# A change to a kernel

A Trainium2 kernel in raw Bass for eight cores. Each change is traced through the code before it is run; then its result is given, and at the end why.

## The reference

~~~python
import jax, jax.numpy as jnp
from jax import lax
import numpy as np
D_MODEL = 1024
BATCH = 8
SEQ = 4096
DEPTH = 4
DEC_BATCH = 32
DEC_SEQ = 32
PAST_LEN = 4096
CHUNK = 64
N_MIXERS = 3
EXPAND = 2
D_INNER = EXPAND * D_MODEL
POOL_WINDOWS = (2, 4, 8, 16)
N_POOL_GROUPS = len(POOL_WINDOWS)
POOL_GROUP = D_INNER // N_POOL_GROUPS
POOL_HIST = max(POOL_WINDOWS) - 1
CONV_WIDTH = 31
CONV_HIST = CONV_WIDTH - 1
SGU_CHUNK = 128
SGU_HEADS = 4
SGU_HEAD_DIM = D_INNER // SGU_HEADS
RMS_EPS = 1e-6
LN_EPS = 1e-5
N_POOL = (DEPTH + 2) // 3
N_CONV = (DEPTH + 1) // 3
N_SGU = DEPTH // 3
kernel_name = 'hybrid_pool_conv_sgu_streaming_step'
def rmsnorm(x, g):
    xf = x.astype(jnp.float32)
    y = xf * lax.rsqrt(jnp.mean(xf * xf, axis=-1, keepdims=True) + RMS_EPS)
    return (y * g.astype(jnp.float32)).astype(x.dtype)
def layernorm(x, g, b):
    xf = x.astype(jnp.float32)
    mu = jnp.mean(xf, axis=-1, keepdims=True)
    var = jnp.mean(jnp.square(xf - mu), axis=-1, keepdims=True)
    y = (xf - mu) * lax.rsqrt(var + LN_EPS) * g.astype(jnp.float32) + b.astype(jnp.float32)
    return y.astype(x.dtype)
def pool_mixer(u, hist, offset, w_grp, scale):
    B, T, E = u.shape
    h = jnp.concatenate([hist.astype(u.dtype), u], axis=1).astype(jnp.float32)
    cs = jnp.concatenate([jnp.zeros_like(h[:, :1]), jnp.cumsum(h, axis=1)], axis=1)
    pos = offset + jnp.arange(T)
    means = []
    for g, w in enumerate(POOL_WINDOWS):
        c0, c1 = g * POOL_GROUP, (g + 1) * POOL_GROUP
        s = cs[:, POOL_HIST + 1:, c0:c1] - cs[:, POOL_HIST + 1 - w:POOL_HIST + 1 - w + T, c0:c1]
        cnt = jnp.minimum(pos + 1, w).astype(jnp.float32)[None, :, None]
        means.append(s / cnt)
    d = (jnp.concatenate(means, axis=-1) - u.astype(jnp.float32)).astype(u.dtype)
    d = d.reshape(B, T, N_POOL_GROUPS, POOL_GROUP)
    y = jnp.einsum('btgc,gcd->btgd', d, w_grp).reshape(B, T, E) * scale
    return y, h[:, -POOL_HIST:].astype(u.dtype)
def conv_mixer(a, hist, w, b, ng, nb):
    h = jnp.concatenate([hist.astype(a.dtype), a], axis=1)
    y = lax.conv_general_dilated(h, w[:, None, :], window_strides=(1,), padding='VALID',
                                 dimension_numbers=('NWC', 'WIO', 'NWC'),
                                 feature_group_count=D_INNER) + b
    y = jax.nn.silu(layernorm(y, ng, nb))
    return y, h[:, -CONV_HIST:]
def sgu_mixer(u, v, ws, bs, ng, nb):
    B, T, E = u.shape
    L = min(T, SGU_CHUNK)
    n = T // L
    vn = layernorm(v, ng, nb)
    mask = jnp.tril(jnp.ones((L, L), dtype=bool))
    wl = ws[:, :L, :L]
    wm = jnp.where(mask[None], wl, jnp.zeros_like(wl))
    vc = vn.reshape(B, n, L, SGU_HEADS, SGU_HEAD_DIM)
    s = jnp.einsum('hij,bnjhc->bnihc', wm, vc) + jnp.transpose(bs[:, :L])[:, :, None]
    y = u * s.reshape(B, T, E)
    return y, vn[:, -L:]
def run_trunk(x, pool_hist, conv_hist, offset, norm_g, pool_in_w, pool_w, pool_scale, pool_out_w,
              conv_in_w, conv_w, conv_b, conv_norm_g, conv_norm_b, conv_out_w,
              sgu_in_w, sgu_norm_g, sgu_norm_b, sgu_w, sgu_b, sgu_out_w, final_g):
    new_pool, new_conv, new_sgu = [], [], []
    for i in range(DEPTH):
        kind, j = i % N_MIXERS, i // N_MIXERS
        h = rmsnorm(x, norm_g[i])
        if kind == 0:
            p = h @ pool_in_w[j]
            u, z = p[..., :D_INNER], p[..., D_INNER:]
            y, st = pool_mixer(u, pool_hist[j], offset, pool_w[j], pool_scale[j])
            out = (y * jax.nn.silu(z)) @ pool_out_w[j]
            new_pool.append(st)
        elif kind == 1:
            p = h @ conv_in_w[j]
            a, gl, z = p[..., :D_INNER], p[..., D_INNER:2 * D_INNER], p[..., 2 * D_INNER:]
            y, st = conv_mixer(a * jax.nn.sigmoid(gl), conv_hist[j], conv_w[j], conv_b[j],
                               conv_norm_g[j], conv_norm_b[j])
            out = (y * jax.nn.silu(z)) @ conv_out_w[j]
            new_conv.append(st)
        else:
            p = h @ sgu_in_w[j]
            u, v, z = p[..., :D_INNER], p[..., D_INNER:2 * D_INNER], p[..., 2 * D_INNER:]
            y, st = sgu_mixer(u, v, sgu_w[j], sgu_b[j], sgu_norm_g[j], sgu_norm_b[j])
            out = (y * jax.nn.silu(z)) @ sgu_out_w[j]
            new_sgu.append(st)
        x = x + out
    return rmsnorm(x, final_g), jnp.stack(new_pool), jnp.stack(new_conv), jnp.stack(new_sgu)
def setup_inputs(seed: int = 0) -> dict:
    key = jax.random.key(seed)
    ks = jax.random.split(key, 24)
    nrm = jax.random.normal
    f32 = jnp.float32
    D, E = D_MODEL, D_INNER
    return {
        'x_prompt': nrm(ks[0], (BATCH, SEQ, D), f32),
        'x_sample': nrm(ks[1], (DEC_BATCH, DEC_SEQ, D), f32),
        'state_pool': nrm(ks[2], (N_POOL, DEC_BATCH, POOL_HIST, E), f32),
        'state_conv': 0.5 * nrm(ks[3], (N_CONV, DEC_BATCH, CONV_HIST, E), f32),
        'norm_g': 1.0 + 0.02 * nrm(ks[4], (DEPTH, D), f32),
        'pool_in_w': nrm(ks[5], (N_POOL, D, 2 * E), f32) * D ** -0.5,
        'pool_w': nrm(ks[6], (N_POOL, N_POOL_GROUPS, POOL_GROUP, POOL_GROUP), f32) * POOL_GROUP ** -0.5,
        'pool_scale': 1.0 + 0.02 * nrm(ks[7], (N_POOL, E), f32),
        'pool_out_w': nrm(ks[8], (N_POOL, E, D), f32) * E ** -0.5,
        'conv_in_w': nrm(ks[9], (N_CONV, D, 3 * E), f32) * D ** -0.5,
        'conv_w': nrm(ks[10], (N_CONV, CONV_WIDTH, E), f32) * CONV_WIDTH ** -0.5,
        'conv_b': 0.02 * nrm(ks[11], (N_CONV, E), f32),
        'conv_norm_g': 1.0 + 0.02 * nrm(ks[12], (N_CONV, E), f32),
        'conv_norm_b': 0.02 * nrm(ks[13], (N_CONV, E), f32),
        'conv_out_w': nrm(ks[14], (N_CONV, E, D), f32) * E ** -0.5,
        'sgu_in_w': nrm(ks[15], (N_SGU, D, 3 * E), f32) * D ** -0.5,
        'sgu_norm_g': 1.0 + 0.02 * nrm(ks[16], (N_SGU, E), f32),
        'sgu_norm_b': 0.02 * nrm(ks[17], (N_SGU, E), f32),
        'sgu_w': nrm(ks[18], (N_SGU, SGU_HEADS, SGU_CHUNK, SGU_CHUNK), f32) * SGU_CHUNK ** -0.5,
        'sgu_b': 1.0 + 0.02 * nrm(ks[19], (N_SGU, SGU_HEADS, SGU_CHUNK), f32),
        'sgu_out_w': nrm(ks[20], (N_SGU, E, D), f32) * E ** -0.5,
        'final_g': 1.0 + 0.02 * nrm(ks[21], (D,), f32),
    }
def reference(x_prompt, x_sample, state_pool, state_conv, norm_g, pool_in_w, pool_w, pool_scale, pool_out_w,
              conv_in_w, conv_w, conv_b, conv_norm_g, conv_norm_b, conv_out_w,
              sgu_in_w, sgu_norm_g, sgu_norm_b, sgu_w, sgu_b, sgu_out_w, final_g):
    b_p = x_prompt.shape[0]
    zero_pool = jnp.zeros((N_POOL, b_p, POOL_HIST, D_INNER), x_prompt.dtype)
    zero_conv = jnp.zeros((N_CONV, b_p, CONV_HIST, D_INNER), x_prompt.dtype)
    y_prompt, new_pool_prompt, new_conv_prompt, new_sgu_prompt = run_trunk(
        x_prompt, zero_pool, zero_conv, 0, norm_g, pool_in_w, pool_w, pool_scale, pool_out_w,
        conv_in_w, conv_w, conv_b, conv_norm_g, conv_norm_b, conv_out_w,
        sgu_in_w, sgu_norm_g, sgu_norm_b, sgu_w, sgu_b, sgu_out_w, final_g)
    y_sample, new_pool_sample, new_conv_sample, new_sgu_sample = run_trunk(
        x_sample, state_pool, state_conv, PAST_LEN, norm_g, pool_in_w, pool_w, pool_scale, pool_out_w,
        conv_in_w, conv_w, conv_b, conv_norm_g, conv_norm_b, conv_out_w,
        sgu_in_w, sgu_norm_g, sgu_norm_b, sgu_w, sgu_b, sgu_out_w, final_g)
    return (y_prompt, y_sample, new_pool_prompt, new_pool_sample, new_conv_prompt, new_conv_sample, new_sgu_prompt, new_sgu_sample)
~~~

## The kernel

This version passes the check below. Parts that the changes do not touch are left out, as marked.

~~~python
import numpy as np
from contextlib import ExitStack
import concourse.bass as bass
import concourse.mybir as mybir
from concourse.bass_utils import run_bass_kernel_spmd
F32 = mybir.dt.float32
BF16 = mybir.dt.bfloat16
ALU = mybir.AluOpType
AF = mybir.ActivationFunctionType
D = 1024
E = 2048
SEQ = 4096
NCORE = 8
NSAMP = 4
SLEN = 32
TP = 512
NG = SEQ // TP
NCH = 120
NSLOT = 9
PF = 6
# ... lines 21 to 33 stand in the diff
B_SGG = 0
B_SGB = B_SGG + 2048
B_BSB = B_SGB + 2048
# ... lines 37 to 45 stand in the diff
    def __init__(self):
        self.ops = []
        self.last_w = {}
        self.readers = {}
        self.dcount = {}
        self.tag = None
    def add(self, eng, fn, reads=(), writes=(), dkey=None, ndma=1):
        op = Op()
        op.eng, op.fn, op.mark, op.markno, op.dkey, op.dval = eng, fn, False, 0, dkey, 0
        op.idx = len(self.ops)
        op.tag = self.tag
        deps = set()
        for k in reads:
            w = self.last_w.get(k)
            if w is not None:
                deps.add(w)
        for k in writes:
            w = self.last_w.get(k)
            if w is not None:
                deps.add(w)
            for r in self.readers.get(k, ()):
                deps.add(r)
        wset = set(writes)
        for k in writes:
            self.last_w[k] = op
            self.readers[k] = []
        for k in reads:
            if k not in wset:
                self.readers.setdefault(k, []).append(op)
        deps.discard(op)
        op.deps = deps
        if dkey is not None:
            self.dcount[dkey] = self.dcount.get(dkey, 0) + ndma
            op.dval = 16 * self.dcount[dkey]
        self.ops.append(op)
        return op
def build_program(depth=4, ngroups=NG):
    nc = bass.Bass("TRN2", target_bir_lowering=False)
    S = Sched()
    def dram(name, shape, dt, kind):
        return nc.dram_tensor(name, shape, dt, kind=kind).ap()
    xT = dram("xT", [8, 128, SEQ + NSAMP * SLEN], F32, "ExternalInput")
    wst = dram("wst", [NCH, 128, 2048], F32, "ExternalInput")
    params = dram("params", [128, NPAR], F32, "ExternalInput")
    bcin = dram("bcin", [128, NBC], F32, "ExternalInput")
    sgwT = dram("sgwT", [128, 4, 128], F32, "ExternalInput")
    stpool = dram("stpool", [2, NSAMP, 128, 240], F32, "ExternalInput")
    stconv = dram("stconv", [NSAMP, 128, 480], F32, "ExternalInput")
    yT = dram("yT", [8, 128, SEQ + NSAMP * SLEN], F32, "ExternalOutput")
    o_poolp = dram("o_poolp", [2, 128, 240], F32, "ExternalOutput")
    o_pools = dram("o_pools", [2, NSAMP, 128, 240], F32, "ExternalOutput")
    o_convp = dram("o_convp", [128, 480], F32, "ExternalOutput")
    o_convs = dram("o_convs", [NSAMP, 128, 480], F32, "ExternalOutput")
# ... lines 99 to 105 stand in the diff
    ps = es.enter_context(nc.psum_tensor("ps", [128, 4096], F32))
    x = sb("x", [128, 8, 544], F32)
    h = sb("h", [128, 8, 544], BF16)
    ym = sb("ym", [128, 16, 544], BF16)
    big = sb("big", [128, 16, BIGW], F32)
    slots = sb("slots", [128, NSLOT, 2048], BF16)
    stg = sb("stg", [128, 2, 2048], F32)
    par = sb("par", [128, NPAR], F32)
    bc = sb("bc", [128, NBC], F32)
    sgw32 = sb("sgw32", [128, 4, 128], F32)
    wmT = sb("wmT", [128, 4, 128], BF16)
    ones_d = sb("ones_d", [128, 128], BF16)
    ones_e = sb("ones_e", [128, 128], BF16)
    epsb = sb("epsb", [128, 2], F32)
    pool_hp = sb("pool_hp", [128, 2, 16, 15], F32)
    conv_hp = sb("conv_hp", [128, 16, 30], F32)
    st_pool = sb("st_pool", [128, 2, 240], F32)
# ... lines 123 to 146 stand in the diff
    assert tuple(vrawB.shape) == (128, 2048), vrawB.shape
    mv = sb("mv", [128, 2, 4], F32)
    state = {"tile": 0, "loaded": 0, "par": 0, "fine": 0}
    def next_tile(G):
        n = len(G["tiles"])
        t = state["tile"] % n
        state["tile"] = (t + 1) % n
        return G["tiles"][t]
    def psap(tile, bi, n, p0=0, p1=128, off=0):
        b = tile[bi]
        return ps[p0:p1, b * 512 + off: b * 512 + off + n]
    def PK(tile):
        return [("psb", b) for b in tile]
    def gstruct(g):
        even = (g % 2 == 0)
        if even:
            return dict(T=544, segs=[(0, 512), (512, 32)], blocks=[(0, 272), (272, 272)], s=g // 2,
                        tiles=[(0, 1), (2, 3), (4, 5)], aux=(6, 7), xi=0, g=g)
        return dict(T=512, segs=[(0, 512)], blocks=[(0, 512)], s=None,
                    tiles=[(b,) for b in range(7)], aux=(7,), xi=(1 if PINGPONG else 0), g=g)
# ... lines 167 to 172 left out
    def pieces(G, c0, n, H):
        out = []
        for si, (s0, sn) in enumerate(G["segs"]):
            lo, hi = max(c0, s0), min(c0 + n, s0 + sn)
            if lo < hi:
                seqoff = H + (0 if si == 0 else 512 + H) + (lo - s0)
                cloff = (0 if si == 0 else 512 + H) + (lo - s0)
                out.append((lo, hi - lo, seqoff, cloff))
        return out
    def issue_load(gi):
# ... lines 183 to 185 left out
        if grp == 0:
            st = gi % 2
# ... lines 188 to 211 left out
    def mm_tile(G, tile, nk, lhs_fn, rhs_fn, reads):
        def fn(e):
            inst = None
            for k in range(nk):
                for bi, (c0, n) in enumerate(G["blocks"]):
                    inst = e.matmul(psap(tile, bi, n), lhsT=lhs_fn(k), rhs=rhs_fn(k, c0, n),
                                    start=(k == 0), stop=(k == nk - 1))
            return inst
        S.add("pe", fn, reads=reads, writes=[*PK(tile)])
    def inproj(G, sl, m2, tile):
        if state["fine"] > 0:
            state["fine"] -= 1
            for k in range(8):
                def fn(e, k=k):
                    inst = None
                    for bi, (c0, n) in enumerate(G["blocks"]):
                        inst = e.matmul(psap(tile, bi, n), lhsT=slots[:, sl, k * 256 + m2 * 128: k * 256 + m2 * 128 + 128],
                                        rhs=h[:, k, c0:c0 + n], start=(k == 0), stop=(k == 7))
                    return inst
# ... lines 231 to 236 left out
    def blockwise(eng, G, fn_block, reads, writes):
        def fn(e):
            inst = None
            for bi, (c0, n) in enumerate(G["blocks"]):
                inst = fn_block(e, bi, c0, n)
            return inst
        S.add(eng, fn, reads=reads, writes=writes)
    def rmsnorm(G, gcol0, out_fn, out_keys, sq=None, sqk="h"):
        T = G["T"]
# ... lines 246 to 262 left out
        for k in range(8):
            S.add("dve", lambda e, k=k: e.scalar_tensor_tensor(out=out_fn(k), in0=XAP(G, k, 0, T),
                                                               scalar=par[:, gcol0 + k: gcol0 + k + 1],
                                                               in1=rs[:, 0:T], op0=ALU.mult, op1=ALU.mult),
                  reads=[XK(G, k), ("rs",)], writes=[out_keys(k)])
    def outproj(G, gbase, c_first):
        for m in range(8):
            sl = use_chunk(gbase + c_first + m)
            tile = next_tile(G)
            if m == 0:
                for k in range(16):
                    def ofn(e, k=k, sl=sl, tile=tile):
                        inst = None
                        for bi, (c0, n) in enumerate(G["blocks"]):
                            inst = e.matmul(psap(tile, bi, n), lhsT=slots[:, sl, k * 128:(k + 1) * 128],
                                            rhs=ym[:, k, c0:c0 + n], start=(k == 0), stop=(k == 15))
                        return inst
                    S.add("pe", ofn, reads=[("slot", sl), ("ym", k)], writes=[*PK(tile)])
            else:
                mm_tile(G, tile, 16, lambda k, sl=sl: slots[:, sl, k * 128:(k + 1) * 128],
                        lambda k, c0, n: ym[:, k, c0:c0 + n],
                        reads=[("slot", sl)] + [("ym", k) for k in range(16)])
            blockwise("dve", G, lambda e, bi, c0, n, m=m, tile=tile: e.tensor_tensor(
# ... lines 286 to 304 stand in the diff
        W = H + 512 + ((H + 32) if G["s"] is not None else 0)
        offS = H + 512 + H
        if not skip_norm:
            rmsnorm(G, P_NORMG + 8 * l, lambda k: h[:, k, 0:T], lambda k: ("h", k))
            state["fine"] = 2
        for gq in range(4):
            w = POOL_WINDOWS[gq]
            cu = [cbase + gq * 5 + 0, cbase + gq * 5 + 1]
            cz = [cbase + gq * 5 + 2, cbase + gq * 5 + 3]
            cg = cbase + gq * 5 + 4
            for m in range(4):
                ct = 4 * gq + m
                sl = use_chunk(gbase + cu[m // 2])
                tile = next_tile(G)
                inproj(G, sl, m % 2, tile)
                p = state["par"]
                state["par"] ^= 1
                ub = seqb[:, p, :]
                S.add("pool", lambda e, p=p, ct=ct: e.tensor_copy(out=seqb[:, p, 0:H], in_=pool_hp[:, j, ct, :]),
                      reads=[("pool_hp", j, ct)], writes=[("seqb", p)])
                if G["s"] is not None:
# ... lines 326 to 374 left out
            for m in range(4):
# ... lines 376 to 379 left out
                blockwise("act", G, lambda e, bi, c0, n, ct=ct, tile=tile: e.activation(
                    out=big[:, ct, c0:c0 + n], in_=psap(tile, bi, n), func=AF.Silu),
                    reads=[*PK(tile)], writes=[("big", ct)])
            slg = use_chunk(gbase + cg)
            for m in range(4):
                ct = 4 * gq + m
                tile = next_tile(G)
                mm_tile(G, tile, 4, lambda k, m=m, slg=slg: slots[:, slg, k * 512 + m * 128:k * 512 + m * 128 + 128],
                        lambda k, c0, n: dbuf[:, k, c0:c0 + n],
                        reads=[("slot", slg)] + [("d", k) for k in range(4)])
                blockwise("dve", G, lambda e, bi, c0, n, ct=ct, tile=tile: e.scalar_tensor_tensor(
                    out=ym[:, ct, c0:c0 + n], in0=psap(tile, bi, n),
                    scalar=par[:, P_PSCALE + j * 16 + ct:P_PSCALE + j * 16 + ct + 1],
                    in1=big[:, ct, c0:c0 + n], op0=ALU.mult, op1=ALU.mult),
                    reads=[*PK(tile), ("big", ct)], writes=[("ym", ct)])
        if G["s"] is not None:
            s = G["s"]
            S.add("sp", lambda e, s=s: [e.dma_start(out=o_pools[j, s], in_=pso[:, j, :])],
                  reads=[("pso", j)], writes=[("o_pools", j, s)], dkey=("pso", j))
        S.tag = (g, S.tag[1][:2] + 'o')
        if pre_out is not None:
# ... lines 401 to 509 stand in the diff
                inst = None
                for bi, (c0, n) in enumerate(G["blocks"]):
                    inst = e.matmul(psap(G["aux"], bi, n), lhsT=ones_e[:, :], rhs=t16[:, p, c0:c0 + n],
# ... lines 513 to 543 stand in the diff
            for bi, (c0, n) in enumerate(G["blocks"]):
                for (lo, ln, so, co) in pieces(G, c0, n, H):
                    inst = e.activation(out=sA[:, co:co + ln], in_=psap(G["aux"], bi, ln, off=lo - c0), func=AF.Copy)
            return inst
# ... lines 548 to 556 stand in the diff
                for (lo, ln, so, co) in pieces(G, 0, T, H):
                    inst = e.activation(out=t16[:, p, lo:lo + ln], in_=big[:, ct, co:co + ln], func=AF.Square)
                return inst
            S.add("act", sqf, reads=[("big", ct)], writes=[("t16", p)])
            def vfn(e, p=p, ct=ct):
                inst = None
                for bi, (c0, n) in enumerate(G["blocks"]):
                    inst = e.matmul(psap(G["aux"], bi, n), lhsT=ones_e[:, :], rhs=t16[:, p, c0:c0 + n],
                                    start=(ct == 0), stop=(ct == 15))
                return inst
            S.add("pe", vfn, reads=[("t16", p)], writes=[*PK(G["aux"])])
        def revac(e):
            inst = None
            for bi, (c0, n) in enumerate(G["blocks"]):
                for (lo, ln, so, co) in pieces(G, c0, n, H):
                    inst = e.activation(out=rs[:, co:co + ln], in_=psap(G["aux"], bi, ln, off=lo - c0), func=AF.Sqrt,
                                        bias=epsb[:, 1:2], scale=1.0)
            return inst
        S.add("act", revac, reads=[*PK(G["aux"])], writes=[("rs",)])
        S.add("dve", lambda e: e.reciprocal(out=rs[:, 0:Wc], in_=rs[:, 0:Wc]), reads=[("rs",)], writes=[("rs",)])
        S.tag = (g, 'L1c')
        for pr in range(8):
            slz = use_chunk(gbase + cbase + 16 + pr)
            for m2 in range(2):
# ... lines 581 to 591 left out
                S.add("act", lambda e, ct=ct: e.activation(out=big[:, ct, 0:Wc], in_=big[:, ct, 0:Wc], func=AF.Silu,
                                                           bias=par[:, P_CONVNB + ct:P_CONVNB + ct + 1],
                                                           scale=par[:, P_CONVNG + ct:P_CONVNG + ct + 1]),
# ... lines 595 to 606 left out
        S.tag = (g, S.tag[1][:2] + 'o')
        outproj(G, gbase, cbase + 24)
    def sgu_layer(G, g, gbase, cbase, l):
        T = G["T"]
# ... lines 611 to 617 left out
        Gv["tiles"] = [(b,) for b in range(8)]
        def vstage(tci):
# ... lines 620 to 660 left out
            S.add("act", lambda e, nt=nt, bs=bs: e.activation(out=mv[0:nt, bs, 2:3], in_=mv[0:nt, bs, 1:2], func=AF.Sqrt,
                                                              bias=epsb[0:nt, 1:2], scale=1.0),
# ... lines 663 to 714 left out
        S.tag = (g, 'L2u')
        for pr in range(8):
            slu = use_chunk(gbase + cbase + 8 + 2 * pr)
            slz = use_chunk(gbase + cbase + 8 + 2 * pr + 1)
            for m2 in range(2):
# ... lines 720 to 722 left out
                tZ = next_tile(G)
                inproj(G, slz, m2, tZ)
                p = state["par"]
                state["par"] ^= 1
                blockwise("act", G, lambda e, bi, c0, n, p=p, tZ=tZ: e.activation(
                    out=t32[:, p, c0:c0 + n], in_=psap(tZ, bi, n), func=AF.Silu),
                    reads=[*PK(tZ)], writes=[("t32", p)])
                blockwise("dve", G, lambda e, bi, c0, n, p=p, tU=tU: e.tensor_tensor(
                    out=t32[:, p, c0:c0 + n], in0=psap(tU, bi, n), in1=t32[:, p, c0:c0 + n], op=ALU.mult),
                    reads=[*PK(tU), ("t32", p)], writes=[("t32", p)])
                S.add("pool", lambda e, p=p, ct=ct: e.tensor_tensor(out=ym[:, ct, 0:T], in0=t32[:, p, 0:T],
                                                                    in1=big[:, ct, 0:T], op=ALU.mult),
                      reads=[("t32", p), ("big", ct)], writes=[("ym", ct)])
        S.tag = (g, S.tag[1][:2] + 'o')
        outproj(G, gbase, cbase + 24)
    S.add("sp", lambda e: [e.dma_start(out=par[:, :], in_=params[:, :])], writes=[("par",)], dkey=("par",))
    S.add("sp", lambda e: [e.dma_start(out=bc[:, :], in_=bcin[:, :])], writes=[("bc",)], dkey=("bc",))
    S.add("sp", lambda e: [e.dma_start(out=sgw32[:, :, :], in_=sgwT[:, :, :])], writes=[("sgw32",)], dkey=("sgw32",))
    S.add("pool", lambda e: e.memset(ones_d[:, :], 1.0 / D), writes=[("ones",)])
    S.add("pool", lambda e: e.memset(ones_e[:, :], 1.0 / E), writes=[("ones",)])
    S.add("pool", lambda e: e.memset(epsb[:, 0:1], RMS_EPS), writes=[("eps",)])
# ... lines 744 to 750 stand in the diff
    S.add("pool", lambda e: e.memset(big[:, :, :], 0.0), writes=[("big", ct) for ct in range(16)])
    for hd in range(4):
# ... lines 753 to 762 stand in the diff
        G = gstruct(g)
        for k in range(8):
            if G["xi"] == 0:
                S.add("sp", lambda e, g=g, k=k: [e.dma_start(out=x[:, k, 0:512], in_=xT[k, :, g * 512:(g + 1) * 512])],
                      writes=[("x", k)], dkey=("x", k))
            else:
                S.add("sp", lambda e, g=g, k=k: [e.dma_start(out=stg2d[:, k * 512:(k + 1) * 512], in_=xT[k, :, g * 512:(g + 1) * 512])],
                      reads=[("stg", 0), ("stg", 1)], writes=[("xo", k), ("stg", 0), ("stg", 1)], dkey=("x", k))
        if G["s"] is not None:
            s = G["s"]
            S.add("sp", lambda e, s=s: [e.dma_start(out=x[:, :, 512:544],
                                                      in_=xT[:, :, SEQ + s * 32:SEQ + (s + 1) * 32].rearrange("k p t -> p k t"))],
                  writes=[("x", k) for k in range(8)], dkey=("xs",))
            S.add("sp", lambda e, s=s: [e.dma_start(out=st_pool[:, :, :], in_=stpool[:, s, :, :].rearrange("j p f -> p j f"))],
                  writes=[("st_pool",)], dkey=("st_pool",))
            S.add("sp", lambda e, s=s: [e.dma_start(out=st_conv[:, :], in_=stconv[s])],
                  writes=[("st_conv",)], dkey=("st_conv",))
    loaded_x = set()
    early_norm = set()
    for g in range(ngroups):
        G = gstruct(g)
        T = G["T"]
# ... lines 785 to 788 left out
        S.tag = (g, 'L0')
        if depth >= 1:
            pool_layer(G, g, gbase, L0, 0, 0, skip_norm=(g in early_norm))
        S.tag = (g, 'L1')
        if depth >= 2:
            conv_layer(G, g, gbase, L1, 1)
        S.tag = (g, 'L2')
        if depth >= 3:
            sgu_layer(G, g, gbase, L2, 2)
        S.tag = (g, 'L3')
# ... lines 799 to 810 left out
        S.tag = (g, 'FIN')
        rmsnorm(G, P_FINALG, lambda k, T=T: big[:, k, 0:T], lambda k: ("big", k), sq=ym, sqk="ym")
# ... lines 813 to 841 left out
    def emit(engname, handle):
        waited = {}
        for op in ops:
            if op.eng != engname:
                continue
            for d in sorted(op.deps, key=lambda o: o.idx):
                if d.dkey is not None:
                    sem, val = dsem[d.dkey], d.dval
# ... lines 850 to 856 left out
                if waited.get(key, 0) >= val:
# ... lines 858 to 865 left out
            if op.dkey is not None:
                for inst in r:
                    inst.then_inc(dsem[op.dkey], 16)
# ... lines 869 to 899 left out
def _pack_weights(pool_in_w, pool_w, pool_out_w, conv_in_w, conv_out_w, sgu_in_w, sgu_out_w):
    ch = []
    def pool(j):
        for gq in range(4):
# ... lines 904 to 911 left out
    for pr in range(8):
        ch.append(_in_chunk(conv_in_w[0], 256 * pr))
        ch.append(_in_chunk(conv_in_w[0], E + 256 * pr))
    for pr in range(8):
# ... lines 916 to 920 left out
    for pr in range(8):
        ch.append(_in_chunk(sgu_in_w[0], 256 * pr))
        ch.append(_in_chunk(sgu_in_w[0], 2 * E + 256 * pr))
    for m in range(8):
        ch.append(_out_chunk(sgu_out_w[0], m))
    pool(1)
    assert len(ch) == NCH
    return np.stack(ch).astype(np.float32)
def _colvec(v, nt):
    return np.asarray(v, np.float32).reshape(nt, 128).T
_PROG = {}
DBG_TAGS = {}
def kernel(x_prompt, x_sample, state_pool, state_conv, norm_g, pool_in_w, pool_w, pool_scale, pool_out_w,
           conv_in_w, conv_w, conv_b, conv_norm_g, conv_norm_b, conv_out_w,
           sgu_in_w, sgu_norm_g, sgu_norm_b, sgu_w, sgu_b, sgu_out_w, final_g, _depth=4, _ngroups=NG):
    f = lambda a: np.asarray(a, np.float32)
    x_prompt, x_sample, state_pool, state_conv = f(x_prompt), f(x_sample), f(state_pool), f(state_conv)
    wst = _pack_weights(f(pool_in_w), f(pool_w), f(pool_out_w), f(conv_in_w), f(conv_out_w), f(sgu_in_w), f(sgu_out_w))
    par = np.zeros((128, NPAR), np.float32)
    for l in range(4):
        par[:, P_NORMG + 8 * l:P_NORMG + 8 * l + 8] = _colvec(f(norm_g)[l], 8)
# ... lines 942 to 949 stand in the diff
    bcin = np.zeros((128, NBC), np.float32)
    bcin[:, B_SGG:B_SGG + 2048] = f(sgu_norm_g)[0][None, :]
    bcin[:, B_SGB:B_SGB + 2048] = f(sgu_norm_b)[0][None, :]
    bcin[:, B_BSB:B_BSB + 512] = f(sgu_b)[0].reshape(1, 512)
    jj = np.arange(128)
    bcin[:, B_MASK:B_MASK + 128] = (jj[:, None] <= jj[None, :]).astype(np.float32)
# ... lines 956 to 962 stand in the diff
        xt = np.empty((8, 128, SEQ + NSAMP * SLEN), np.float32)
        xt[:, :, :SEQ] = x_prompt[c].T.reshape(8, 128, SEQ)
        xs = x_sample[NSAMP * c:NSAMP * (c + 1)].reshape(NSAMP * SLEN, D)
        xt[:, :, SEQ:] = xs.T.reshape(8, 128, NSAMP * SLEN)
        sp = state_pool[:, NSAMP * c:NSAMP * (c + 1)]
        sp = sp.transpose(0, 1, 3, 2).reshape(2, NSAMP, 16, 128, 15).transpose(0, 1, 3, 2, 4).reshape(2, NSAMP, 128, 240)
        sc = state_conv[0, NSAMP * c:NSAMP * (c + 1)]
        sc = sc.transpose(0, 2, 1).reshape(NSAMP, 16, 128, 30).transpose(0, 2, 1, 3).reshape(NSAMP, 128, 480)
        in_maps.append({"xT": xt, "wst": wst, "params": par, "bcin": bcin, "sgwT": sgwT,
                        "stpool": np.ascontiguousarray(sp), "stconv": np.ascontiguousarray(sc)})
    key = (_depth, _ngroups)
    if key not in _PROG:
        _PROG[key] = build_program(_depth, _ngroups)
    res = run_bass_kernel_spmd(_PROG[key], in_maps, core_ids=list(range(NCORE)))
    R = res.results
    y_prompt = np.empty((8, SEQ, D), np.float32)
    y_sample = np.empty((32, SLEN, D), np.float32)
    npp = np.empty((2, 8, 15, E), np.float32)
    nps = np.empty((2, 32, 15, E), np.float32)
    ncp = np.empty((1, 8, 30, E), np.float32)
    ncs = np.empty((1, 32, 30, E), np.float32)
# ... lines 984 to 1001 left out
~~~

## The check

Each version is built for the chip and then run in the instruction-level simulator with its race detector on. The run must end, and the outputs must be finite and agree with the reference within bounds. A version can fail by a data race, a semaphore race, a deadlock, NaN or inf, wrong values, a read of memory that it has not written, or a refusal by the build. The simulator fills memory that was never written with NaN and refuses most reads of bytes that still belong to an earlier tile. The race detector takes semaphore waits and drains, with what follows from them, as order. Queue order serves between TensorE's matmuls and transposes, except in the row-tile case below; on another engine it does not order a compute instruction's write after an earlier compute instruction's read, whatever the distance. It also counts as data races, when nothing orders them, two engines on one PSUM bank and 32-partition quadrant, reads included; two matmuls from different row tiles of one tiling mode into one bank and quadrant; and two Pool instructions in which different Q7 cores both read or both write the same 16 partitions, the cores being counted from each operand's start partition. A wait on an engine's compute instruction covers its earlier compute instructions. Most reads of SBUF or PSUM bytes last written under another tensor's name are refused, padding included.

## Change 1, to the kernel above

~~~diff
--- before.py
+++ after.py
@@ -21,13 +21,18 @@
 RMS_EPS = 1e-6
 LN_EPS = 1e-5
 POOL_WINDOWS = (2, 4, 8, 16)
-BIGW = 512 + 30 + 32
+BIGW = 512 + 7 + 32
 SEQW = 512 + 60 + 32
+CPAD = 31
+HC = 7
+ASW = 512 + HC + 32 + HC
+AGW = 512 + CPAD + 32
+NASH = 3
 P_NORMG = 0
 P_FINALG = P_NORMG + 32
 P_PSCALE = P_FINALG + 8
 P_CONVW = P_PSCALE + 32
-P_CONVB = P_CONVW + 496
+P_CONVB = P_CONVW + 512
 P_CONVNG = P_CONVB + 16
 P_CONVNB = P_CONVNG + 16
 NPAR = P_CONVNB + 16
@@ -37,9 +42,8 @@
 B_MASK = B_BSB + 512
 B_RATIO = B_MASK + 128
 B_IDENT = B_RATIO + 64
-NBC = B_IDENT + 128
+NBC = B_IDENT + 32
 PINGPONG = True
-NPE = 19
 class Op:
     __slots__ = ("eng", "fn", "deps", "mark", "markno", "dkey", "dval", "idx", "tag")
 class Sched:
@@ -99,7 +103,9 @@
     o_sgup = dram("o_sgup", [128, 2048], F32, "ExternalOutput")
     o_sgus = dram("o_sgus", [NSAMP, SLEN, 2048], F32, "ExternalOutput")
     wq = dram("wq", [NCH, 128, 2048], BF16, "Internal")
-    dgq = dram("dgq", [16, 128, NPE * 128], BF16, "Internal")
+    dgq = dram("dgq", [16, 128, 1024], BF16, "Internal")
+    asc = dram("asc", [16, 128, CPAD + SEQ], BF16, "Internal")
+    ascs = dram("ascs", [NSAMP, 16, 128, CPAD + SLEN], BF16, "Internal")
     es = ExitStack()
     def sb(name, shape, dt):
         return es.enter_context(nc.sbuf_tensor(name, shape, dt))
@@ -123,24 +129,22 @@
     st_conv = sb("st_conv", [128, 480], F32)
     pso = sb("pso", [128, 2, 240], F32)
     cso = sb("cso", [128, 480], F32)
-    seqb = sb("seqb", [128, 4, SEQW], F32)
+    seqb = sb("seqb", [128, 2, SEQW], F32)
+    wdt = sb("wdt", [128, 2, 1024], BF16)
     sA = sb("sA", [128, SEQW], F32)
     sB = sb("sB", [128, SEQW], F32)
     dbuf = sb("dbuf", [128, 4, 544], BF16)
     dbuf2 = dbuf[:, :, :].rearrange("p a b -> p (a b)")
     t32 = sb("t32", [128, 2, 544], F32)
     t16 = sb("t16", [128, 2, 544], BF16)
-    rs = sb("rs", [128, BIGW], F32)
+    rs = sb("rs", [128, SEQW], F32)
     vraw = sb("vraw", [128, 2048], F32)
     bst = sb("bst", [128, 2, 24], F32)
-    agb = sb("agb", [128, 2, SEQW], BF16)
-    ident_bf = sb("ident_bf", [128, 128], BF16)
+    agb = sb("agb", [128, 4, AGW], BF16)
     ym2d = ym[:, :, :].rearrange("p a b -> p (a b)")
-    DGOFF = [0, 5 * 544]
-    dg = ym2d
+    ash = [ym2d[:, q * 4 * ASW:(q + 1) * 4 * ASW].rearrange("p (g t) -> p g t", g=4) for q in range(NASH)]
+    ASHK = [[("ym", c) for c in range(q * 4 * ASW // 544, ((q + 1) * 4 * ASW - 1) // 544 + 1)] for q in range(NASH)]
     stg2d = stg[:, :, :].rearrange("p a b -> p (a b)")
-    DGK = [[("ym", c) for c in range(0, 5)], [("ym", c) for c in range(5, 10)]]
-    assert NPE * 128 <= 5 * 544
     dgs = vraw[:, :].bitcast(BF16)
     vrawB = ym2d[:, 0:4096].bitcast(F32)
     vnbB = ym2d[:, 4096:6144]
@@ -286,19 +290,15 @@
                 out=XAP(G, m, c0, n), in0=psap(tile, bi, n), in1=XAP(G, m, c0, n), op=ALU.add),
                 reads=[*PK(tile), XK(G, m)], writes=[XK(G, m)])
     def gen_dg(ct):
-        for k in range(NPE):
-            wcol = par[:, P_CONVW + ct * 31 + k:P_CONVW + ct * 31 + k + 1]
-            if k % 2 == 0:
-                S.add("act", lambda e, k=k, wcol=wcol: e.activation(
-                    out=dgs[:, k * 128:(k + 1) * 128], in_=ident_bf[:, :], func=AF.Copy, scale=wcol),
-                    reads=[("ident",)], writes=[("dgs", k)])
-            else:
-                S.add("pool", lambda e, k=k, wcol=wcol: e.tensor_scalar(
-                    out=dgs[:, k * 128:(k + 1) * 128], in0=ident_bf[:, :], scalar1=wcol, scalar2=1.0,
-                    op0=ALU.mult, op1=ALU.mult),
-                    reads=[("ident",)], writes=[("dgs", k)])
-        S.add("act", lambda e, ct=ct: [e.dma_start(out=dgq[ct], in_=dgs[:, 0:NPE * 128])],
-              reads=[("dgs", k) for k in range(NPE)], writes=[("dgq", ct)], dkey=("dgs",))
+        hf = ct % 2
+        wc = par[:, P_CONVW + ct * 32:P_CONVW + ct * 32 + 32]
+        S.add("pool", lambda e, hf=hf, wc=wc: e.tensor_tensor(
+            out=dgs[:, hf * 1024:(hf + 1) * 1024].rearrange("p (a b) -> p a b", b=32),
+            in0=wc.unsqueeze(2).broadcast_to([128, 32, 32]),
+            in1=bc[:, B_IDENT:B_IDENT + 32].unsqueeze(1).broadcast_to([128, 32, 32]), op=ALU.mult),
+            reads=[], writes=[("dgs", hf)])
+        S.add("sp", lambda e, ct=ct, hf=hf: [e.dma_start(out=dgq[ct], in_=dgs[:, hf * 1024:(hf + 1) * 1024])],
+              reads=[("dgs", hf)], writes=[("dgq", ct)], dkey=("dgs", hf))
     def pool_layer(G, g, gbase, cbase, j, l, skip_norm=False, pre_out=None):
         H = 15
         T = G["T"]
@@ -401,109 +401,104 @@
             pre_out()
         outproj(G, gbase, cbase + 20)
     def conv_layer(G, g, gbase, cbase, l):
-        H = 30
         T = G["T"]
-        W = H + 512 + ((H + 32) if G["s"] is not None else 0)
-        Wc = W - H
-        offS = H + 512 + H
+        smp = G["s"] is not None
+        H = HC
+        Wc = 512 + ((HC + 32) if smp else 0)
         rmsnorm(G, P_NORMG + 8 * l, lambda k: h[:, k, 0:T], lambda k: ("h", k))
         state["fine"] = 2
-        cblocks = [(0, 287), (287, 287)] if G["s"] is not None else [(0, 512)]
-        halves = [(0, Wc // 2), (Wc // 2, Wc - Wc // 2)]
-        fr = {}
-        tile_a = {}
-        def front1(ct):
+        cblocks = [(0, 276), (276, 275)] if smp else [(0, 512)]
+        def front(ct):
             pr, m2 = ct // 2, ct % 2
             sla = use_chunk(gbase + cbase + 2 * pr)
             slg = use_chunk(gbase + cbase + 2 * pr + 1)
-            if len(G["tiles"]) == 3:
-                tA = G["tiles"][0 if ct % 2 == 0 else 2]
-                tG = G["tiles"][1]
-            else:
-                tA = next_tile(G)
-                tG = next_tile(G)
+            tA = next_tile(G)
             inproj(G, sla, m2, tA)
+            tG = next_tile(G)
             inproj(G, slg, m2, tG)
-            tile_a[ct] = tA
             p = ct % 2
             q = ct % 4
-            S.add("sp", lambda e, p=p, ct=ct: [e.dma_start(out=dg[:, DGOFF[p]:DGOFF[p] + NPE * 128], in_=dgq[ct])],
-                  reads=[("dgq", ct)], writes=DGK[p], dkey=("dg", p))
             blockwise("act", G, lambda e, bi, c0, n, p=p, tG=tG: e.activation(
                 out=t32[:, p, c0:c0 + n], in_=psap(tG, bi, n), func=AF.Sigmoid),
                 reads=[*PK(tG)], writes=[("t32", p)])
-            S.add("pool", lambda e, q=q, ct=ct: e.tensor_copy(out=seqb[:, q, 0:H], in_=conv_hp[:, ct, :]),
-                  reads=[("conv_hp", ct)], writes=[("seqb", q)])
-            if G["s"] is not None:
-                S.add("pool", lambda e, q=q, ct=ct: e.tensor_copy(out=seqb[:, q, H + 512:H + 512 + H],
+            if smp:
+                S.add("pool", lambda e, q=q, ct=ct: e.tensor_copy(out=agb[:, q, 513:512 + CPAD],
                                                                   in_=st_conv[:, ct * 30:(ct + 1) * 30]),
-                      reads=[("st_conv",)], writes=[("seqb", q)])
+                      reads=[("st_conv",)], writes=[("agb", q)])
             def glu(e, p=p, q=q, tA=tA):
                 inst = None
                 for bi, (c0, n) in enumerate(G["blocks"]):
-                    for (lo, ln, so, co) in pieces(G, c0, n, H):
-                        inst = e.tensor_tensor(out=seqb[:, q, so:so + ln], in0=psap(tA, bi, ln, off=lo - c0),
+                    for (lo, ln, so, co) in pieces(G, c0, n, 0):
+                        oo = lo if lo < 512 else lo + CPAD
+                        inst = e.tensor_tensor(out=agb[:, q, oo:oo + ln], in0=psap(tA, bi, ln, off=lo - c0),
                                                in1=t32[:, p, lo:lo + ln], op=ALU.mult)
                 return inst
-            S.add("dve", glu, reads=[*PK(tA), ("t32", p)], writes=[("seqb", q)])
-        def front2(ct):
-            p = ct % 2
+            S.add("dve", glu, reads=[*PK(tA), ("t32", p)], writes=[("agb", q)])
+            bl = len(G["blocks"]) - 1
+            c0l = G["blocks"][bl][0]
+            if smp:
+                S.add("dve", lambda e, p=p, tA=tA, ct=ct: e.tensor_tensor(
+                    out=cso[:, ct * 30:(ct + 1) * 30], in0=psap(tA, bl, 30, off=514 - c0l),
+                    in1=t32[:, p, 514:544], op=ALU.mult),
+                    reads=[*PK(tA), ("t32", p)], writes=[("cso",)])
+            if g == ngroups - 1:
+                S.add("dve", lambda e, p=p, tA=tA, ct=ct: e.tensor_tensor(
+                    out=conv_hp[:, ct, :], in0=psap(tA, bl, 30, off=482 - c0l),
+                    in1=t32[:, p, 482:512], op=ALU.mult),
+                    reads=[*PK(tA), ("t32", p)], writes=[("conv_hp", ct)])
+        def spread_put(ct):
             q = ct % 4
-            S.add("act", lambda e, p=p, q=q: e.activation(out=agb[:, p, 0:W], in_=seqb[:, q, 0:W], func=AF.Copy),
-                  reads=[("seqb", q)], writes=[("agb", p)])
-            S.add("pool", lambda e, q=q, ct=ct: e.tensor_copy(out=conv_hp[:, ct, :], in_=seqb[:, q, 512:512 + H]),
-                  reads=[("seqb", q)], writes=[("conv_hp", ct)])
-            if G["s"] is not None:
-                S.add("pool", lambda e, q=q, ct=ct: e.tensor_copy(out=cso[:, ct * 30:(ct + 1) * 30],
-                                                                  in_=seqb[:, q, offS + 2:offS + 32]),
-                      reads=[("seqb", q)], writes=[("cso",)])
-        def front(ct):
-            front1(ct)
-            front2(ct)
-        acc_tile = {}
-        def pe_taps(ct):
-            p = ct % 2
-            tAcc = tile_a[ct] if len(G["tiles"]) == 3 else next_tile(G)
-            acc_tile[ct] = tAcc
-            def pfn(e, p=p, tAcc=tAcc):
-                inst = None
-                for k in range(NPE):
-                    for bi, (c0, n) in enumerate(cblocks):
-                        inst = e.matmul(psap(tAcc, bi, n), lhsT=dg[:, DGOFF[p] + k * 128:DGOFF[p] + (k + 1) * 128],
-                                        rhs=agb[:, p, k + c0:k + c0 + n], start=(k == 0), stop=(k == NPE - 1))
-                return inst
-            S.add("pe", pfn, reads=[("agb", p)] + DGK[p], writes=[*PK(tAcc)])
-        def f0(ct):
-            q = ct % 4
-            tAcc = acc_tile[ct]
-            k = NPE
-            wcol = par[:, P_CONVW + ct * 31 + k:P_CONVW + ct * 31 + k + 1]
-            def fn(e, q=q, ct=ct, wcol=wcol, k=k, tAcc=tAcc):
+            def put(e, q=q, ct=ct):
+                r = [e.dma_start(out=asc[ct, :, CPAD + g * 512:CPAD + (g + 1) * 512], in_=agb[:, q, 0:512])]
+                if smp:
+                    r.append(e.dma_start(out=ascs[G["s"], ct], in_=agb[:, q, 512:AGW]))
+                return r
+            S.add("sp", put, reads=[("agb", q)], writes=[("asc", ct)], dkey=("agb", q), ndma=2 if smp else 1)
+        def load_wd(ct):
+            w2 = ct % 2
+            S.add("sp", lambda e, w2=w2, ct=ct: [e.dma_start(out=wdt[:, w2, :], in_=dgq[ct])],
+                  reads=[("dgq", ct)], writes=[("wdt", w2)], dkey=("wdt", w2))
+        def spread_get(ct):
+            b = ct % NASH
+            def get(e, b=b, ct=ct):
+                r = []
+                for i in range(4):
+                    c0 = g * 512 + 8 * i
+                    r.append(e.dma_start(out=ash[b][32 * i:32 * i + 32, :, 0:512 + HC],
+                                         in_=asc[ct, :, c0:c0 + 512 + HC].rearrange("(g c) t -> c g t", g=4)))
+                    if smp:
+                        r.append(e.dma_start(out=ash[b][32 * i:32 * i + 32, :, 512 + HC:ASW],
+                                             in_=ascs[G["s"], ct, :, 8 * i:8 * i + 32 + HC].rearrange("(g c) t -> c g t", g=4)))
+                return r
+            S.add("sp", get, reads=[("asc", ct)], writes=ASHK[b], dkey=("ash", b), ndma=8 if smp else 4)
+        def taps(ct):
+            b = ct % NASH
+            w2 = ct % 2
+            tile = next_tile(G)
+            def pfn(e, b=b, w2=w2, tile=tile):
                 inst = None
                 for bi, (c0, n) in enumerate(cblocks):
-                    inst = e.scalar_tensor_tensor(out=big[:, ct, c0:c0 + n], in0=seqb[:, q, k + c0:k + c0 + n],
-                                                  scalar=wcol, in1=psap(tAcc, bi, n), op0=ALU.mult, op1=ALU.add)
+                    for k in range(8):
+                        for gq in range(4):
+                            inst = e.matmul(psap(tile, bi, n, p0=32 * gq, p1=32 * gq + 32),
+                                            lhsT=wdt[:, w2, (gq * 8 + k) * 32:(gq * 8 + k) * 32 + 32],
+                                            rhs=ash[b][:, gq, c0 + k:c0 + k + n],
+                                            start=(k == 0), stop=(k == 7))
                 return inst
-            S.add("dve", fn, reads=[("seqb", q), *PK(tAcc)], writes=[("big", ct)])
-        def rest(cts, mid):
-            ks = list(range(NPE + 1, 31))
-            for i, k in enumerate(ks):
-                if i == len(ks) // 2 and mid is not None:
-                    mid()
-                for ct in cts:
-                    q = ct % 4
-                    wcol = par[:, P_CONVW + ct * 31 + k:P_CONVW + ct * 31 + k + 1]
-                    S.add("dve", lambda e, q=q, ct=ct, wcol=wcol, k=k: e.scalar_tensor_tensor(
-                        out=big[:, ct, 0:Wc], in0=seqb[:, q, k:k + Wc], scalar=wcol,
-                        in1=big[:, ct, 0:Wc], op0=ALU.mult, op1=ALU.add),
-                        reads=[("seqb", q), ("big", ct)], writes=[("big", ct)])
+            S.add("pe", pfn, reads=ASHK[b] + [("wdt", w2)], writes=[*PK(tile)])
+            def ev(e, ct=ct, tile=tile):
+                inst = None
+                for bi, (c0, n) in enumerate(cblocks):
+                    inst = e.tensor_scalar(out=big[:, ct, c0:c0 + n], in0=psap(tile, bi, n),
+                                           scalar1=par[:, P_CONVB + ct:P_CONVB + ct + 1], scalar2=None, op0=ALU.add)
+                return inst
+            S.add("dve", ev, reads=[*PK(tile)], writes=[("big", ct)])
         def tail(ct):
             p = ct % 2
             def cbf(e, p=p, ct=ct):
                 inst = None
                 for (lo, ln, so, co) in pieces(G, 0, T, H):
-                    inst = e.activation(out=t16[:, p, lo:lo + ln], in_=big[:, ct, co:co + ln], func=AF.Identity,
-                                        bias=par[:, P_CONVB + ct:P_CONVB + ct + 1], scale=1.0)
+                    inst = e.activation(out=t16[:, p, lo:lo + ln], in_=big[:, ct, co:co + ln], func=AF.Copy)
                 return inst
             S.add("act", cbf, reads=[("big", ct)], writes=[("t16", p)])
             def mfn(e, p=p, ct=ct):
@@ -513,31 +508,18 @@
                                     start=(ct == 0), stop=(ct == 15))
                 return inst
             S.add("pe", mfn, reads=[("t16", p)], writes=[*PK(G["aux"])])
-        front1(0)
-        front1(1)
-        front2(0)
-        front2(1)
-        pe_taps(0)
-        pe_taps(1)
-        f0(0)
-        f0(1)
-        for pr in range(8):
-            c0, c1 = 2 * pr, 2 * pr + 1
-            mid = None
-            if pr < 7:
-                front1(c0 + 2)
-                front1(c1 + 2)
-                front2(c0 + 2)
-                front2(c1 + 2)
-                pe_taps(c0 + 2)
-                pe_taps(c1 + 2)
-                mid = (lambda a=c0 + 2, b=c1 + 2: (f0(a), f0(b)))
-            if pr > 0:
-                tail(c0 - 2)
-                tail(c1 - 2)
-            rest([c0, c1], mid)
-        tail(14)
-        tail(15)
+        for st in range(16 + 4):
+            if st < 16:
+                front(st)
+                spread_put(st)
+            if 0 <= st - 1 < 16:
+                spread_get(st - 1)
+            if 0 <= st - 2 < 16:
+                load_wd(st - 2)
+            if 0 <= st - 3 < 16:
+                taps(st - 3)
+            if 0 <= st - 4 < 16:
+                tail(st - 4)
         S.tag = (g, 'L1b')
         def mevac(e):
             inst = None
@@ -548,9 +530,8 @@
         S.add("act", mevac, reads=[*PK(G["aux"])], writes=[("sA",)])
         for ct in range(16):
             p = ct % 2
-            S.add("dve", lambda e, ct=ct: e.scalar_tensor_tensor(out=big[:, ct, 0:Wc], in0=big[:, ct, 0:Wc],
-                                                                 scalar=par[:, P_CONVB + ct:P_CONVB + ct + 1],
-                                                                 in1=sA[:, 0:Wc], op0=ALU.add, op1=ALU.subtract),
+            S.add("dve", lambda e, ct=ct: e.tensor_tensor(out=big[:, ct, 0:Wc], in0=big[:, ct, 0:Wc],
+                                                          in1=sA[:, 0:Wc], op=ALU.subtract),
                   reads=[("big", ct), ("sA",)], writes=[("big", ct)])
             def sqf(e, p=p, ct=ct):
                 inst = None
@@ -744,7 +725,7 @@
     S.add("pool", lambda e: e.memset(epsb[:, 1:2], LN_EPS), writes=[("eps",)])
     S.add("pool", lambda e: e.memset(pool_hp[:, :, :, :], 0.0), writes=[("pool_hp", j, ct) for j in range(2) for ct in range(16)])
     S.add("pool", lambda e: e.memset(conv_hp[:, :, :], 0.0), writes=[("conv_hp", ct) for ct in range(16)])
-    S.add("pool", lambda e: e.memset(seqb[:, :, :], 0.0), writes=[("seqb", q) for q in range(4)])
+    S.add("pool", lambda e: e.memset(seqb[:, :, :], 0.0), writes=[("seqb", q) for q in range(2)])
     S.add("pool", lambda e: e.memset(sA[:, :], 0.0), writes=[("sA",)])
     S.add("pool", lambda e: e.memset(sB[:, :], 0.0), writes=[("sB",)])
     S.add("pool", lambda e: e.memset(rs[:, :], 1.0), writes=[("rs",)])
@@ -753,10 +734,11 @@
         S.add("dve", lambda e, hd=hd: e.tensor_tensor(out=wmT[:, hd, :], in0=sgw32[:, hd, :],
                                                       in1=bc[:, B_MASK:B_MASK + 128], op=ALU.mult),
               reads=[("sgw32",), ("bc",)], writes=[("wmT",)])
-    S.add("dve", lambda e: e.tensor_copy(out=ident_bf[:, :], in_=bc[:, B_IDENT:B_IDENT + 128]),
-          reads=[("bc",)], writes=[("ident",)])
-    S.add("pool", lambda e: e.memset(agb[:, :, :], 0.0), writes=[("agb", 0), ("agb", 1)])
-    CONST_KEYS = [("par",), ("bc",), ("ones",), ("eps",), ("ident",)]
+    S.add("pool", lambda e: e.memset(agb[:, :, :], 0.0), writes=[("agb", q) for q in range(4)])
+    S.add("sp", lambda e: [e.dma_start(out=asc[:, :, 0:CPAD].rearrange("c p t -> p c t"),
+                                       in_=agb[:, 0, 0:16 * CPAD].rearrange("p (c t) -> p c t", t=CPAD))],
+          reads=[("agb", 0)], writes=[("asc", ct) for ct in range(16)], dkey=("asc0",))
+    CONST_KEYS = [("par",), ("bc",), ("ones",), ("eps",)]
     for eng in ("pe", "act", "dve", "pool"):
         S.add(eng, None, reads=CONST_KEYS, writes=[])
     def load_x(g):
@@ -942,8 +924,9 @@
     par[:, P_FINALG:P_FINALG + 8] = _colvec(f(final_g), 8)
     for j in range(2):
         par[:, P_PSCALE + 16 * j:P_PSCALE + 16 * j + 16] = _colvec(f(pool_scale)[j], 16)
-    cw = f(conv_w)[0]
-    par[:, P_CONVW:P_CONVW + 496] = cw.T.reshape(16, 128, 31).transpose(1, 0, 2).reshape(128, 496)
+    cw = np.zeros((32, E), np.float32)
+    cw[1:] = f(conv_w)[0]
+    par[:, P_CONVW:P_CONVW + 512] = cw.reshape(4, 8, 16, 4, 32).transpose(0, 4, 2, 3, 1).reshape(128, 512)
     par[:, P_CONVB:P_CONVB + 16] = _colvec(f(conv_b)[0], 16)
     par[:, P_CONVNG:P_CONVNG + 16] = _colvec(f(conv_norm_g)[0], 16)
     par[:, P_CONVNB:P_CONVNB + 16] = _colvec(f(conv_norm_b)[0], 16)
@@ -956,7 +939,7 @@
     for gq, w in enumerate(POOL_WINDOWS):
         t = np.arange(16)
         bcin[:, B_RATIO + 16 * gq:B_RATIO + 16 * gq + 16] = (w / np.minimum(t + 1, w)).astype(np.float32)[None, :]
-    bcin[:, B_IDENT:B_IDENT + 128] = np.eye(128, dtype=np.float32)
+    bcin[:, B_IDENT:B_IDENT + 32] = np.tile(np.eye(32, dtype=np.float32), (4, 1))
     sgwT = np.ascontiguousarray(f(sgu_w)[0].transpose(2, 0, 1))
     in_maps = []
     for c in range(NCORE):
~~~

### Trace

1. Hunks in order.
- Constants: `BIGW` 574→551, `HC`=7, `CPAD`=31, `ASW`=558, `AGW`=575, `P_CONVW` block 496→512, identity 128→32 columns, `NPE` removed.
- DRAM: `dgq` narrowed to 1024; `asc` and `ascs` added.
- SBUF: `seqb` 4→2 slots, `wdt` added, `rs` widened to 604, `agb` [4,575], `ident_bf` gone; `ash`/`ASHK` are views of `ym`.
- `gen_dg`: one Pool product per ct, then an SP store, semaphore ("dgs", hf).
- `conv_layer`: GLU to bf16 `agb`, put to DRAM, four shifted loads, PE taps into 32-partition outputs, bias in `ev`, a five-stage pipeline.
- LayerNorm subtract: bias dropped. Setup: memsets, `asc` pad DMA, `CONST_KEYS`. Host: packing of weights and identity.

2. Space. Changes per partition in bytes: seqb −4832, wdt +4096, agb +2184, rs +120, ident_bf −256, big −1472, par +64, bc −384. The net is −480, so the allocation shrinks.

3. Are the weights placed correctly? `cw.reshape(4, 8, 16, 4, 32)` splits the tap into i,k and the channel into ct,gq,c; `transpose(0, 4, 2, 3, 1)` gives partition 32i+c and column ct*32+gq*8+k. `gen_dg` multiplies by an identity whose entry is 1 where p%32 equals b, giving `wdt` column (gq*8+k)*32+b. `taps` reads exactly `(gq * 8 + k) * 32`. The padded tap is tap+1, and the original reads time t+tap−30, which is asc index 31+t+tap−30 = t+tap+1. Partition 32i+c loads from `g * 512 + 8 * i`, and `c0 + k` supplies the rest. The indices agree.

4. Bounds. For g=0, i=3 the load reads asc 24..542, and put wrote up to CPAD+512=543 exclusive: exact. For g=7 the end is 3584+543=4127=31+4096. Sample: 24+39=63=CPAD+32. `ash` in an even group: cblocks (0,276),(276,275) with k=7 end at 558=ASW. In an odd group the reads end at 519, which is the loaded width. No unwritten column is read.

5. Sample layout in `agb`. Column 512 is pad and keeps the memset zero, since GLU writes below 512 or at lo+31≥543. History occupies 513..542. `ascs` receives 512..574, all written. `pieces` with H=7 puts sample output at 519, which reads ash columns 519+t+k, the sample region. Output columns 512..518 mix prompt and sample values but are finite; later norm and activation readers take `pieces` where printed, and the operations across 0:Wc do not mix columns.

6. Can `rs` or `sA` gaps make NaN? `sA` was memset to 0 and holds finite pool data later. `rs` columns 512..518 were memset to 1.0 and hold positive results of the preceding rmsnorm in an even group, so `reciprocal` over 0:551 stays finite. Where the rmsnorm fills `rs` is in left-out lines; its printed final read is `rs[:, 0:T]`, T=544, so those columns are filled.

7. PSUM. Each tap matmul contracts 128 partitions and writes 32 partitions at 32*gq. Four groups are open in one bank. Does `start` for gq=1 clear gq=0? The Trainium skill (PSUM) says that `first_mm` clears bits for the bank only over the quadrants written, and groups in different quadrants are independent. All matmuls share one full-height row tile, and only their column tiles differ, so there is no row-tile conflict. Start partition 96 is among those the TensorE page lists for column tiles. Widths 276, 275, 512 fit a bank.

8. Overlapping `ash` views. 4*ASW=2232: view 0 holds columns 0..2231 (keys 0..4), view 1 keys 4..8, view 2 keys 8..12; the end is 6696, below 8704. get(1) becomes last writer of ("ym",4). Does taps(0) lose its wait on get(0)? No: keys 0..3 still name get(0). get(3) rewrites keys 0..4; readers include taps(0), added at st=3 before get(3) at st=4. taps(1) then reads key 4, whose writer is get(3): an extra wait only, and keys 5..7 keep get(1). For view 2, taps(2) has keys 9..12 for get(2). The next conv use or the L1c writes of `ym` find the readers by key. The views' bytes are disjoint.

9. Deadlock? Every dependency points to an op added earlier, and each engine emits in that order. get(3) waits for taps(0); taps(1) waits for get(3); put(4) waits for GLU(4), whose matmuls precede taps(1). There is no cycle.

10. DRAM ordering. Both DMAs of a put count: `ndma=2 if smp else 1`, with two list entries; get has 8 or 4, matching. `spread_get` reads ("asc",ct), so it waits for the put's full count. Group g reads 31 columns written by group g−1: put(g) depends on put(g−1) as last writer, or on its reader get(g−1), so the chain covers them. The pad DMA writes all ("asc",ct) keys and precedes put(0). Queue order between DMAs is not relied on.

11. Semaphore reuse. ("agb",0) serves ct=0 then ct=4. The next writer of `agb` slot 0 (Pool history copy, or GLU in odd groups) has put(0) among its readers, so put(4) is issued only after put(0)'s whole total. In even groups GLU(4) depends on the Pool copy, which already waited. ("wdt",w2) and ("ash",b) loads likewise wait for the earlier taps, which waited for the whole previous load. ("dgs",hf): the Pool rewrite waits for its DMA reader. No intermediate count is waited on.

12. `gen_dg` has `reads=[]` though it reads `par` and `bc`. Pool waits on both through `CONST_KEYS`, if the call comes later. The call site is left out; the old form also read `par` with no key. The `vraw` alias with sgu is reached only after taps consumed every `dgq` row, provided the calls precede conv. The broadcast Pool operands are fp32 SBUF with zero steps and a bf16 SBUF output, with no PSUM.

13. State outputs. `cso`: block 1, off=514−272=242, 30 columns, ending at the block width 272. `conv_hp` at g=7: off=482, ending at 512. Both are fp32 DVE products with t32 of the same time. All cso writes are on DVE, so the last one covers the earlier ones for the output DMA. `t32` is rewritten only after these readers, as each lists ("t32", p).

14. Bias. It is now in `ev`; `tail` takes a plain Copy and the subtract uses only `sA`, so it counts once. All 31 taps use bf16 operands against 19 before, accumulated in fp32; this is a small extra rounding, followed by bf16 work anyway.

15. Removed names. `W`, `offS`, `halves` do not appear in printed remaining conv lines; lines 581–591 and 595–606 are left out. Printed `seqb` uses index the two-valued `state["par"]`. `agb` pad source 0:496 fits 575.

16. Weighing. No fault follows from the printed lines. The riskiest access is the shifted reload from `asc` into overlapping-key `ym` views; `reads=[("asc", ct)], writes=ASHK[b]` closes it. Remaining doubt lies in the builder's acceptance of the column-tiled outputs and broadcasts, and the bf16 bound. The forecast is that the version passes.

Verdict before the run: it passes the check (chance of passing: 82 in 100).

### Result

The version passed the check. It also gave the right result on a Trainium2 chip.

## Why change 1 passed

A near version gave wrong values:

~~~text
output 0 (8, 4096, 1024): relative error 4.622e-01 (under 2e-2 is asked for); farthest at (7, 589, 882): -1.5662561655044556 for 1.4517419338226318
output 1 (32, 32, 1024): relative error 4.445e-01 (under 2e-2 is asked for); farthest at (3, 21, 410): 0.5829467177391052 for -1.6956322193145752
output 2 (2, 8, 15, 2048): relative error 3.200e-01 (under 2e-2 is asked for); farthest at (1, 2, 0, 859): 2.2633891105651855 for -0.09875017404556274
output 3 (2, 32, 15, 2048): relative error 2.991e-01 (under 2e-2 is asked for); farthest at (1, 6, 0, 658): 0.5417410731315613 for -1.4728829860687256
[cut]
~~~

From that version to this one:

~~~diff
--- before.py
+++ after.py
@@ -447,8 +447,6 @@
                     in1=t32[:, p, 482:512], op=ALU.mult),
                     reads=[*PK(tA), ("t32", p)], writes=[("conv_hp", ct)])
-        def spread(ct):
+        def spread_put(ct):
             q = ct % 4
-            b = ct % NASH
-            w2 = ct % 2
             def put(e, q=q, ct=ct):
                 r = [e.dma_start(out=asc[ct, :, CPAD + g * 512:CPAD + (g + 1) * 512], in_=agb[:, q, 0:512])]
@@ -457,6 +455,10 @@
                 return r
             S.add("sp", put, reads=[("agb", q)], writes=[("asc", ct)], dkey=("agb", q), ndma=2 if smp else 1)
+        def load_wd(ct):
+            w2 = ct % 2
             S.add("sp", lambda e, w2=w2, ct=ct: [e.dma_start(out=wdt[:, w2, :], in_=dgq[ct])],
                   reads=[("dgq", ct)], writes=[("wdt", w2)], dkey=("wdt", w2))
+        def spread_get(ct):
+            b = ct % NASH
             def get(e, b=b, ct=ct):
                 r = []
@@ -507,14 +509,16 @@
                 return inst
             S.add("pe", mfn, reads=[("t16", p)], writes=[*PK(G["aux"])])
-        LAG = NASH
-        for ct in range(16 + LAG):
-            if ct < 16:
-                front(ct)
-                spread(ct)
-            if ct >= LAG:
-                taps(ct - LAG)
-            if ct >= LAG + 1:
-                tail(ct - LAG - 1)
-        tail(15)
+        for st in range(16 + 4):
+            if st < 16:
+                front(st)
+                spread_put(st)
+            if 0 <= st - 1 < 16:
+                spread_get(st - 1)
+            if 0 <= st - 2 < 16:
+                load_wd(st - 2)
+            if 0 <= st - 3 < 16:
+                taps(st - 3)
+            if 0 <= st - 4 < 16:
+                tail(st - 4)
         S.tag = (g, 'L1b')
         def mevac(e):
~~~

`Sched.add` derives each dependency from ops already listed, so it orders accesses but cannot notice that a buffer was refilled before its consumer was listed. This rule comes from the code: a read takes `self.last_w.get(k)`.

The pass therefore rests on listing order. `if 0 <= st - 3 < 16:` lists `taps(0)` at st=3. `spread_get(st - 1)` lists get(3), the next user of `ash[0]`, at st=4. `load_wd(st - 2)` lists the next load of `wdt[:, 0, :]`, for ct=2, also at st=4. Both then wait for taps(0) as a reader.

The near version called `spread(ct)` whole, with `LAG = NASH` = 3. The load of wdt slot 0 for ct=2 was listed in trip 2, and get(3) into `ash[0]` in trip 3, before `taps(ct - LAG)` listed taps(0). So taps(0) multiplied ct=3's activations by ct=2's weights. All accesses were ordered and finite, which fits the message: wrong values with relative errors of 0.30 to 0.46 in the printed outputs, both prompt and sample, and no race. The message names no buffer, so the attribution comes from the differing lines. Slot counts confirm it: distance 3 overruns two wdt slots and three ash slots. This version leaves distance 1 for wdt and 2 for ash.

The trace in hindsight. The forecast was right. Step 8 decided it for `ash`: "taps(0), added at st=3 before get(3) at st=4". For `wdt`, step 11 only says the loads "likewise wait for the earlier taps"; that holds (st=3 before st=4) but was not counted.

Step 16 is false in "`reads=[("asc", ct)], writes=ASHK[b]` closes it": the near version has that same line and still failed. What closes it is the stage order in the `for st in range(16 + 4)` loop. Other numbers recount correctly, the −480 bytes included.

The result settles the doubts on column-tiled outputs, broadcasts and the bf16 bound, on the chip too. Steps 6, 12 and 15 rested partly on left-out lines.

To carry over. In a software pipeline whose scheduler derives dependencies from listing order, check for every rotating buffer that the refill of a slot is listed after the slot's last consumer, by comparing load-to-use distance with slot count; a missed case gives ordered but wrong values.
